# A change to a kernel

A Trainium2 kernel in raw Bass. Each change is traced through the code before it is run; then its result is given, and at the end why.

## The inputs

From the reference program:

~~~python
D_MODEL = 1024
BATCH = 1
SEQ = 256
DEPTH = 2
CONF_WIDTH = 512
CONF_KERNEL = 31
SSM_D_INNER = 1024
SSM_HEADDIM = 64
SSM_HEADS = SSM_D_INNER // SSM_HEADDIM
SSM_GROUPS = 2
SSM_STATE = 128
SSM_CONV = 4
SSM_CHUNK = 128
SSM_XBC = SSM_D_INNER + 2 * SSM_GROUPS * SSM_STATE
ATTN_HEADS = 8
ATTN_HEAD_DIM = 64
ATTN_WIDTH = ATTN_HEADS * ATTN_HEAD_DIM
MOBA_BLOCK = 256
MOBA_TOPK = 3
MOBA_Q_CHUNK = 64
FFN_DENSE = 2816
N_EXPERTS = 8
MOE_TOPK = 2
FFN_EXPERT = 3584
N_BRANCHES = 3
EPS = 1e-6
IN_SPLITS = (2 * CONF_WIDTH, SSM_D_INNER, SSM_XBC, SSM_HEADS, 3 * ATTN_WIDTH, N_BRANCHES * D_MODEL)
IN_WIDTH = 2 * CONF_WIDTH + SSM_D_INNER + SSM_XBC + SSM_HEADS + 3 * ATTN_WIDTH + N_BRANCHES * D_MODEL
kernel_name = 'hybrid_conformer_ssd_moba_moe_block'
~~~

The reference program's inputs, by name, type and shape:

~~~text
x: float32 [1, 256, 1024]
c: float32 [1, 1024]
norm1_w: float32 [2, 1024]
norm2_w: float32 [2, 1024]
ada_w: float32 [2, 1024, 6144]
ada_b: float32 [2, 6144]
w_in: float32 [2, 1024, 8208]
conf_conv_w: float32 [2, 31, 512]
conf_conv_b: float32 [2, 512]
conf_ln_w: float32 [2, 512]
conf_ln_b: float32 [2, 512]
conf_out: float32 [2, 512, 1024]
ssm_conv_w: float32 [2, 4, 1536]
ssm_conv_b: float32 [2, 1536]
ssm_dt_bias: float32 [2, 16]
ssm_A_log: float32 [2, 16]
ssm_D: float32 [2, 16]
ssm_norm_w: float32 [2, 1024]
ssm_out: float32 [2, 1024, 1024]
attn_out: float32 [2, 512, 1024]
mix_out: float32 [2, 1024, 1024]
ffn_w_gate: float32 [1, 1024, 2816]
ffn_w_up: float32 [1, 1024, 2816]
ffn_w_down: float32 [1, 2816, 1024]
moe_router_w: float32 [1, 1024, 8]
moe_router_b: float32 [1, 8]
moe_w_gate: float32 [1, 8, 1024, 3584]
moe_w_up: float32 [1, 8, 1024, 3584]
moe_w_down: float32 [1, 8, 3584, 1024]
final_norm_w: float32 [1024]
~~~

## The kernel

This version passes the check below. Parts that the changes do not touch are left out, as marked.

~~~python
import concourse.bass as bass
from concourse import mybir
from contextlib import ExitStack
P = 128
D_MODEL, SEQ, DEPTH = 1024, 256, 2
KT = D_MODEL // P
TT = SEQ // P
CONF_WIDTH, CONF_TAPS = 512, 31
CT = CONF_WIDTH // P
HEADS_S, GROUPS = 16, 2
DI = 1024
XT = 12
SSM_TAPS = 4
HEADS_A, DH = 8, 64
IN_WIDTH = 8208
DT_COL = 3584
# ... lines 17 to 19 left out
PADC = CONF_TAPS - 1
VAL, GLU, Z, XBC, Q, K, V, GATE = 0, 4, 8, 16, 28, 32, 36, 40
W_CHUNKS = 32
LOOPED = 12
ADA_CHUNKS = 24
ADA_FIRST = 8
SLOTS = 6
ADA_SLOTS = 2
# ... lines 28 to 35 stand in the diff
        order += [("w", l, n) for n in range(W_CHUNKS)]
        order += [("conf", l, a) for a in range(2)] + [("attn", l, a) for a in range(2)]
        order += [("ssm", l, a) for a in range(4)] + [("mix", l, a) for a in range(4)]
        if l == 0:
            for g in range(GD):
                order += [("g", 0, g), ("u", 0, g)] + ([("d", 0, g - 1)] if g else [])
            order += [("d", 0, GD - 1)]
    plan, last, fills, nxt = {}, {}, [0] * SLOTS, 0
    for key in order:
        if key[0] in "gud":
            slot = {"g": 0, "u": 2, "d": 4}[key[0]] + key[2] % 2
        else:
            slot, nxt = nxt % SLOTS, nxt + 1
        fills[slot] += 1
        plan[key] = (slot, fills[slot], last.get(slot))
        last[slot] = key
    return order, plan, last, fills
def trunk(nc, x, c, norm1_w, norm2_w, ada_w, ada_b, w_in, conf_conv_w, conf_conv_b, conf_ln_w, conf_ln_b, conf_out,
          ssm_conv_w, ssm_conv_b, ssm_dt_bias, ssm_A_log, ssm_D, ssm_norm_w, ssm_out, attn_out, mix_out,
          ffn_w_gate, ffn_w_up, ffn_w_down, moe_router_w, moe_router_b, moe_w_gate, moe_w_up, moe_w_down,
          final_norm_w, out):
# ... lines 57 to 62 left out
    with ctx:
        def sb(name, shape, dt=fp32):
            return ctx.enter_context(nc.sbuf_tensor(name, shape, dt))
        def sem(name):
            return ctx.enter_context(nc.semaphore(name))
        ring = sb("ring", [P, SLOTS, 2048])
        proj = sb("proj", [P, 64, SEQ])
        aring = sb("aring", [P, ADA_SLOTS, 2048])
        xT = sb("xT", [P, KT, SEQ])
        hT = sb("hT", [P, KT, SEQ])
        sq = sb("sq", [P, KT, SEQ])
        xc = sb("xc", [P, XT, SEQ])
# ... lines 75 to 77 left out
        b_tm = sb("b_tm", [P, GROUPS, P])
        heads = sb("heads", [P, 1536])
        cbm = sb("cbm", [P, GROUPS, TT, P])
        ident = sb("ident", [P, P])
# ... lines 82 to 86 left out
        pcol = sb("pcol", [P, DEPTH, ROWS])
        cwcol = sb("cwcol", [P, DEPTH, CONF_TAPS * CT])
        swcol = sb("swcol", [P, DEPTH, SSM_TAPS * XT])
        ccol = sb("ccol", [P, KT])
        dcol = sb("dcol", [P, DEPTH, KT])
# ... lines 92 to 99 left out
        dts = sb("dts", [P, 5, TT, HEADS_S])
        acum = sb("acum", [P, TT, HEADS_S])
        dec = sb("dec", [P, 2, HEADS_S])
# ... lines 103 to 107 left out
        ps = ctx.enter_context(nc.psum_tensor("ps", [P, 8, 512], fp32))
        x_in = proj[:, 0:8, :].rearrange("p (t a) n -> p t (a n)", t=TT)
        xs_tm = proj[:, XBC:XBC + 8, :].rearrange("p (t a) n -> p t (a n)", t=TT)
        prev = proj[:, XBC + 8:XBC + 12, :].rearrange("p (g a) n -> p g (a n)", g=GROUPS)
        xdt = proj[:, 0:8, :].rearrange("p (t a) n -> p t (a n)", t=TT)
        xdtd = sq[:, 0:4, :].rearrange("p a n -> p (a n)")
        ao = proj[:, V:V + 4, :]
        ysq = proj[:, Q:Q + 8, :]
        merged = hT
        xg_next = hT
        hm = proj[:, 0:4, :].rearrange("p (b j) n -> p b j n", b=2)
        sil = proj[:, 4:6, :]
        hsm = proj[:, 44:46, 0:P]
        pg_m = proj[:, 6:8, :]
        ysb = proj[:, 8:16, :].rearrange("p (t a) n -> p t (a n)", t=TT)
        xg = proj[:, 16:24, :]
        h_tm = proj[:, 24:32, :].rearrange("p (t a) n -> p t (a n)", t=TT)
        p_m = proj[:, 40:42, :]
# ... lines 126 to 131 stand in the diff
        pT = heads[:, 768:1536].rearrange("p (b n) -> p b n", b=2)
        aacc = proj[:, GATE:GATE + ADA_CHUNKS, :]
        slot_i = sc[:, 0, 0:SEQ].bitcast(i32)
        prow, cwrow, swrow = (v_tm[:, 0:2, 128 * i:128 * i + 128] for i in range(3))
        dall = v_tm[:, 0:2, 384:384 + HEADS_S]
        rt = cdec[:, :, :].rearrange("p a b -> p (a b)")[:, 0:20 * TT * EXPERTS].rearrange(
            "p (i t e) -> p i t e", t=TT, e=EXPERTS)
        gr = xc[:, 0:6, :].rearrange("p (a b) n -> p a b n", a=3)
        full = [sem(f"ring_full{s}") for s in range(SLOTS)]
        x_in_s = sem("x_loaded")
        par_s = [sem(f"params_loaded{l}") for l in range(DEPTH)]
        cst_s = sem("consts_made")
        pcst = sem("pool_step")
        prow_s = sem("param_rows_transposed")
        pcol_s = sem("param_cols_ready")
        ccol_s = sem("c_act_ready")
        xtr_s = sem("x_transposed")
        x_s = sem("x_ready")
        sq_s = sem("norm_squares")
        st_s = sem("norm_sums")
        var_s = sem("norm_var")
# ... lines 153 to 160 stand in the diff
        dtmm_s = sem("dt_mm")
        dtin_s = sem("dt_biased")
        dtexp_s = sem("dt_exp")
        dt_s = sem("dt_ready")
        dtln_s = sem("dt_ln")
        proj_s = sem("proj_mm")
# ... lines 167 to 215 left out
        mg_s = sem("merge_step")
# ... lines 217 to 239 left out
        vst = sem("vector_step")
# ... lines 241 to 270 left out
        def by_size(eng, count, body):
# ... lines 272 to 274 left out
                    return
                with eng.If(count <= SIZES[i]):
                    body(SIZES[i])
                with eng.Else():
                    at(i + 1)
                    eng.nop()
# ... lines 281 to 290 stand in the diff
                if before is not None:
                    sp.wait_ge(*released(before))
                if kind == "w":
                    src, dst = columns(w_in[l], 256 * a + (HEADS_S if 256 * a >= DT_COL else 0), 256), wide(s)
                elif kind == "conf":
                    src, dst = columns(conf_out[l], 512 * a, 512), half(s)
                elif kind == "attn":
                    src, dst = columns(attn_out[l], 512 * a, 512), half(s)
                elif kind == "ssm":
                    src, dst = columns(ssm_out[l], 256 * a, 256), wide(s)
                elif kind == "mix":
                    src, dst = columns(mix_out[l], 256 * a, 256), wide(s)
                elif kind == "g":
                    src, dst = columns(ffn_w_gate[0], 256 * a, 256), wide(s)
                elif kind == "u":
                    src, dst = columns(ffn_w_up[0], 256 * a, 256), wide(s)
                else:
                    src, dst = ffn_w_down[0][256 * a:256 * a + 256, :].rearrange("(j p) n -> p j n", p=P), rows2(s)
                sp.dma_start(dst, src).then_inc(full[s], 16)
            for s in range(6):
                sp.wait_ge(*released(LAST[s]))
            def expert_loads(e, g, b):
                sp.wait_ge(gu_s, e * (2 * GE) + g * 2 + 2 * GD - 2)
                col = g * 256
                sp.dma_start(wide(b), moe_w_gate[ds(e, 1)].rearrange("e (k p) n -> p (e k) n", p=P)[:, :, ds(col, 256)]
                             ).then_inc(full[b], 16)
                sp.dma_start(wide(2 + b), moe_w_up[ds(e, 1)].rearrange("e (k p) n -> p (e k) n", p=P)[:, :, ds(col, 256)]
                             ).then_inc(full[2 + b], 16)
            def expert_down(e, g, b):
                sp.wait_ge(dn_s, e * GE + g + DN0 + GD - 1)
                q = e * GE + g
                sp.dma_start(rows2(4 + b), moe_w_down.rearrange("e r n -> (e r) n")[ds(q * 256, 256), :]
                             .rearrange("(j p) n -> p j n", p=P)).then_inc(full[4 + b], 16)
            with sp.Fori(0, EXPERTS) as e:
# ... lines 325 to 327 left out
                with sp.Fori(1, GE // 2) as i:
# ... lines 329 to 332 left out
            for t in range(TT):
                sp.wait_ge(o_s, 2 * t + 2)
                sp.dma_start(out[0, t * P:(t + 1) * P, :], o_tm[:, t, :]).then_inc(od_s, 16)
            sp.wait_ge(od_s, 16 * TT)
        @block.gpsimd
        def _(pool):
            g = nc.gpsimd
            g.memset(ones[:, :], 1.0).then_inc(pcst, 1)
            g.memset(ident[:, :], 0.0).then_inc(pcst, 1)
# ... lines 342 to 344 left out
            g.affine_select(out=ident[:, :], in_=ident[:, :], compare_op=ALU.not_equal, fill=1.0, base=0,
                            pattern=[[-1, P]], channel_multiplier=1).then_inc(cst_s, 1)
            g.affine_select(out=triu[:, :], in_=ones[:, :], compare_op=ALU.is_ge, fill=0.0, base=0,
                            pattern=[[1, P]], channel_multiplier=-1).then_inc(cst_s, 1)
            g.affine_select(out=striu[:, :], in_=ones[:, :], compare_op=ALU.is_gt, fill=0.0, base=0,
                            pattern=[[1, P]], channel_multiplier=-1).then_inc(cst_s, 1)
            for c0 in (0, 256):
                g.affine_select(out=amask[:, c0:c0 + P], in_=amask[:, c0:c0 + P], compare_op=ALU.is_ge, fill=NEG,
# ... lines 353 to 365 stand in the diff
                return v.rearrange("(m p) -> m p", p=P)
# ... lines 367 to 373 stand in the diff
                yield swrow[0:SSM_TAPS * XT, l, :], ssm_conv_w[l].rearrange("k (m p) -> (k m) p", p=P)
            for l in (layer,):
                yield wdt[:, l, :, :], w_in[l][:, DT_COL:DT_COL + HEADS_S].rearrange("(k p) n -> p k n", p=P)
                yield dtb[:, l, :], ssm_dt_bias[l:l + 1, :].broadcast_to([P, HEADS_S])
                yield alog[:, l, :], ssm_A_log[l:l + 1, :].broadcast_to([P, HEADS_S])
                yield dall[:, l, :], ssm_D[l:l + 1, :].broadcast_to([P, HEADS_S])
            if layer == 0:
# ... lines 381 to 391 stand in the diff
                    last = nc.tensor.transpose(ps[:, m // 2, (m % 2) * SEQ + t * P:(m % 2) * SEQ + (t + 1) * P],
                                               x_in[:, t, m * P:(m + 1) * P], ident[:, :])
# ... lines 394 to 403 stand in the diff
                for k in range(KT):
                    last = mm(ps[:, 2, 0:SEQ], ones[:, :], sq[:, k, :], start=(k == 0), stop=(k == KT - 1))
# ... lines 406 to 412 stand in the diff
                    last = nc.tensor.transpose(ps[:, 3 + q % 2, j * P:(j + 1) * P],
                                               aacc[:, 2 * q + j // 2, (j % 2) * P:(j % 2 + 1) * P], ident[:, :])
                last.then_inc(atr_s, 1)
            def w_chunk(l, n, s, fill):
                pe.wait_ge(full[s], fill)
                for j in range(2):
# ... lines 419 to 422 left out
            def scores(l, h):
                if h >= 2:
                    pe.wait_ge(msk_s, HEADS_A * l + h - 1)
                p0 = DH * (h % 2)
                q, k = proj[p0:p0 + DH, Q + h // 2, :], proj[p0:p0 + DH, K + h // 2, :]
                mm(ps[:, 3 + h % 2, 0:P], q[:, 0:P], k[:, 0:P], start=True, stop=True)
                mm(ps[:, 3 + h % 2, P:P + SEQ], q[:, P:SEQ], k[:, :], start=True, stop=True).then_inc(sc_s, 1)
            def probs_transpose(l, h):
                pe.wait_ge(pr_s, HEADS_A * l + h + 1)
                for i in range(3):
                    last = nc.tensor.transpose(ps[:, 5 + h % 2, i * P:(i + 1) * P], sc[:, h % 2, (0, 1, 2)[i] * P:
                                               ((0, 1, 2)[i] + 1) * P], ident[:, :])
                last.then_inc(ptr_s, 1)
            def pv(l, h):
# ... lines 437 to 439 left out
                c0, p0 = (h // 2) % 2 * SEQ, DH * (h % 2)
                mm(ps[p0:p0 + DH, 7, c0:c0 + SEQ], v_tm[:, 0, h * DH:(h + 1) * DH], pT[:, h % 2, 0:SEQ],
                   start=True, stop=False)
                mm(ps[p0:p0 + DH, 7, c0 + P:c0 + SEQ], v_tm[:, 1, h * DH:(h + 1) * DH], pT[:, h % 2, SEQ:384],
# ... lines 444 to 453 left out
            def y_batch(l, k):
# ... lines 455 to 458 left out
                for r in range(4):
                    h = 4 * hb + r
                    p0, c0 = DH * (h % 2), (r // 2) * SEQ + cc * P
                    dst = ps[p0:p0 + DH, 5 + hb % 2, c0:c0 + P]
                    last = mm(dst, xdt[:, cc, h * DH:(h + 1) * DH], seg[:, k % 2, r, :], start=True, stop=(cc == 0))
                    if cc == 1:
                        last = mm(dst, prev[:, hb // 2, (h % 8) * DH:(h % 8 + 1) * DH], cdec[:, r, :],
                                  start=False, stop=True)
                last.then_inc(y_s, 1)
            def out_pair(l, idx, s, view, kk, cols, rhs):
                pair = 16 * l + idx
                if pair >= 2:
                    pe.wait_ge(mg_s, pair - 1)
# ... lines 472 to 484 left out
            def down(slot, b, n, first, stop):
                for j in range(2):
                    for t in range((n + P - 1) // P):
                        rows = min(P, n - t * P)
                        for hf in range(2):
                            dst = ps[0:rows, 2 + 2 * t + hf, :] if rows > HALF else ps[HALF * hf:HALF * hf + rows, 4, :]
                            last = mm(dst, hm[:, b, j, t * P:t * P + rows],
                                      rows2(slot)[:, j, hf * 512:(hf + 1) * 512],
                                      start=(first and j == 0), stop=(stop and j == 1))
                last.then_inc(dn_s, 1)
            for l in range(DEPTH):
                if l == 0:
                    for q in range(ADA_FIRST // 2):
                        ada_transpose(0, q)
                norm_sums(2 * l)
                for t in range(TT):
                    for k in range(KT):
                        if t == 0:
                            pe.wait_ge(h_s, 2 * KT * l + k + 1)
                        last = mm(ps[:, 2, 256 + t * HEADS_S:256 + (t + 1) * HEADS_S], hT[:, k, t * P:(t + 1) * P],
                                  wdt[:, l, k, :], start=(k == 0), stop=(k == KT - 1))
# ... lines 506 to 516 left out
                pe.wait_ge(cv_s, CV0 + (l + 1) * CT * CONF_TAPS)
                for k in range(CT):
                    last = mm(ps[:, 2, 0:SEQ], ones[:, :], cacc[:, k, :], start=(k == 0), stop=(k == CT - 1))
# ... lines 520 to 523 left out
                if l == 0:
                    for q in range(ADA_FIRST // 2, ADA_CHUNKS // 2):
                        ada_transpose(0, q)
                    pe.wait_ge(ared_s, ADA_CHUNKS // 2)
# ... lines 528 to 610 left out
                pe.wait_ge(mg_s, 16 * l + 12)
# ... lines 612 to 616 left out
                if l == 0:
# ... lines 618 to 632 left out
                    pe.wait_ge(hm_s, HM0 + 2 * GD)
# ... lines 634 to 674 left out
            with pe.Fori(0, EXPERTS) as e:
# ... lines 676 to 678 left out
                def small_expert():
# ... lines 680 to 689 left out
                    def group_down(gi, b, tiles, groups, first, stop):
                        pe.wait_ge(hm_s, tiles + HM0)
                        nc.tensor.transpose(ps[:, 4 + b, 0:P], hsm[:, b, :], ident[:, :]).then_inc(ht_s, 1)
# ... lines 693 to 747 left out
                def prepare(n):
# ... lines 749 to 751 left out
                    for st in range(slot_tiles):
                        for t in range(TT):
                            last = nc.tensor.transpose(ps[:, 6, st * SEQ + t * P:st * SEQ + (t + 1) * P],
                                                       pg_m[:, t, st * P:(st + 1) * P], ident[:, :])
# ... lines 756 to 769 left out
            norm_sums(2 * DEPTH)
            pe.wait_ge(h_s, (2 * DEPTH + 1) * KT)
            for t in range(TT):
                for m in range(KT):
                    last = nc.tensor.transpose(ps[:, 4 + 2 * t + m // 4, (m % 4) * P:(m % 4 + 1) * P],
                                               hT[:, m, t * P:(t + 1) * P], ident[:, :])
# ... lines 776 to 778 left out
        def _(act):
            a_ = nc.scalar.activation
            steps = [0]
            def then_wait(ins):
                steps[0] += 1
                ins.then_inc(ast, 1)
                act.wait_ge(ast, steps[0])
# ... lines 786 to 793 stand in the diff
                act.wait_ge(var_s, ni + 1)
                a_(rs[:, 1, :], rs[:, 0, :], ACT.Sqrt).then_inc(sd_s, 1)
            def shift(ni, factor, shift_cols):
                for m in range(KT):
                    act.wait_ge(nx_s, KT * ni + m + 1)
                    a_(hT[:, m, :], sq[:, m, :], ACT.Identity, bias=shift_cols[:, m:m + 1],
                       scale=factor[:, m:m + 1]).then_inc(h_s, 1)
            def evac(l, n):
                act.wait_ge(proj_s, W_CHUNKS * l + n + 1)
                a_(proj[:, 2 * n:2 * n + 2, :], ps[:, n % 2, :].rearrange("p (a b) -> p a b", a=2),
                   ACT.Copy).then_inc(ev_s, 1)
            def evac_y(n):
                if n == HALF:
                    for hf in range(2):
                        last = a_(ysb[0:HALF, 0, hf * 512:(hf + 1) * 512], ps[HALF * hf:HALF * (hf + 1), 2, :], ACT.Copy)
                    last.then_inc(ye_s, 1)
                    return
                for t in range((n + P - 1) // P):
                    rows = min(P, n - t * P)
                    for hf in range(2):
                        src = ps[0:rows, 2 + 2 * t + hf, :] if rows > HALF else ps[HALF * hf:HALF * hf + rows, 4, :]
                        last = a_(ysb[0:rows, t, hf * 512:(hf + 1) * 512], src, ACT.Copy)
                last.then_inc(ye_s, 1)
            for l in range(DEPTH):
# ... lines 818 to 820 left out
                a_(dts[:, 1, :, :], dts[:, 1, :, :], ACT.Exp, scale=-1.0).then_inc(dtexp_s, 1)
                a_(alog[:, l, :], alog[:, l, :], ACT.Exp).then_inc(dtexp_s, 1)
                act.wait_ge(dtexp_s, 2 * l + 2)
                a_(dts[:, 2, :, :], dts[:, 1, :, :], ACT.Ln, bias=1.0).then_inc(dtln_s, 1)
# ... lines 825 to 827 left out
                a_(proj[:, GLU:GLU + CT, :], proj[:, GLU:GLU + CT, :], ACT.Sigmoid).then_inc(sig_s, 1)
                for n in range(4, 17):
                    evac(l, n)
                for q in range(3):
                    act.wait_ge(xv_s, 3 * l + q + 1)
                    a_(xc[:, 4 * q:4 * q + 4, :], xc[:, 4 * q:4 * q + 4, :], ACT.Silu).then_inc(xsil_s, 1)
                evac(l, 17)
                a_(proj[:, Z:Z + 8, :], proj[:, Z:Z + 8, :], ACT.Silu).then_inc(zs_s, 1)
                act.wait_ge(cx_s, l + 1)
                a_(csq[:, :, :], cacc[:, :, :], ACT.Square).then_inc(csq_s, 1)
# ... lines 838 to 843 left out
                a_(b_tm[:, :, :], ps[:, 7, 0:SEQ].rearrange("p (a b) -> p a b", a=2), ACT.Copy).then_inc(xse_s, 1)
                act.wait_ge(acs_s, l + 1)
                a_(dec[:, 1, :], dec[:, 0, :], ACT.Exp).then_inc(dcy_s, 1)
                evac(l, 19)
                act.wait_ge(cvr_s, l + 1)
                a_(rs[:, 1, :], rs[:, 0, :], ACT.Sqrt).then_inc(csd_s, 1)
# ... lines 850 to 854 left out
                def lmat_exp(k):
# ... lines 856 to 858 left out
                    a_(seg[:, k % 2, :, :], seg[:, k % 2, :, :], ACT.Exp).then_inc(ls_s, 1)
                for i in range(12):
# ... lines 861 to 870 left out
                    if i == 0:
                        for t in range(TT):
                            act.wait_ge(vt_s, 2 * l + t + 1)
                            a_(v_tm[:, t, :], ps[:, 5 + t, :], ACT.Copy).then_inc(vtm_s, 1)
                    if 1 <= i <= 4:
                        for h in (2 * i - 2, 2 * i - 1):
                            act.wait_ge(ptr_s, HEADS_A * l + h + 1)
                            a_(pT[:, h % 2, :], ps[:, 5 + h % 2, 0:384], ACT.Copy).then_inc(pte_s, 1)
                    if i == 4:
                        for g in range(GROUPS):
                            act.wait_ge(stt_s, 2 * l + g + 1)
                            a_(prev[:, g, :], ps[:, 5 + g, :], ACT.Copy).then_inc(prev_s, 1)
# ... lines 883 to 887 left out
                for g in range(GROUPS):
                    act.wait_ge(yz_s, 4 * l + 2 * g + 2)
                    a_(ysq[:, 4 * g:4 * g + 4, :], proj[:, Z + 4 * g:Z + 4 * g + 4, :], ACT.Square).then_inc(gsq_s, 1)
                act.wait_ge(gv_s, l + 1)
                a_(gr[:, 1, :, :], gr[:, 0, :, :], ACT.Sqrt).then_inc(gsd_s, 1)
                norm(2 * l + 1)
                shift(2 * l + 1, acolw[:, 1, :], modc[:, 24:32])
                if l == 0:
                    for T in range(2 * GD):
                        act.wait_ge(gu_s, T + 1)
                        a_(sil[:, T % 2, :], ps[:, T % 2, 0:SEQ], ACT.Silu).then_inc(sil_s, 1)
                    act.wait_ge(dn_s, DN0 + GD)
# ... lines 900 to 906 left out
            a_(rt[:, 8, :, 1:2], rt[:, 8, :, 0:1], ACT.Exp).then_inc(rx_s, 1)
            act.wait_ge(rk_s, 2)
            with act.Fori(0, EXPERTS) as e:
                count = act.value_load(cnt[0:1, ds(e, 1)], min_val=0, max_val=SEQ)
                def expert(n):
                    if n == HALF:
                        with act.Fori(0, GE // 2) as i:
                            for b in range(2):
                                act.wait_ge(gu_s, e * (2 * GE) + i * 4 + 2 * GD + 2 * b + 2)
                                for j in range(2):
                                    a_(sil[:, b, HALF * j:HALF * (j + 1)], ps[:, b, HALF * j:HALF * (j + 1)],
                                       ACT.Silu).then_inc(sil_s, 1)
                        act.wait_ge(dn_s, e * GE + DN0 + GD + GE)
                        evac_y(n)
                        return
                    with act.Fori(0, GE) as i:
                        for j in range(2):
                            act.wait_ge(gu_s, e * (2 * GE) + i * 2 + 2 * GD + j + 1)
                            a_(sil[:, j, 0:n], ps[:, j, 0:n], ACT.Silu).then_inc(sil_s, 1)
                    act.wait_ge(dn_s, e * GE + DN0 + GD + GE)
                    evac_y(n)
                by_size(act, count, expert)
            norm(2 * DEPTH)
            for m in range(KT):
                act.wait_ge(nx_s, KT * 2 * DEPTH + m + 1)
                a_(hT[:, m, :], sq[:, m, :], ACT.Copy, scale=pcol[:, 0, R_FN + m:R_FN + m + 1]).then_inc(h_s, 1)
            for q in range(2 * TT):
                act.wait_ge(fin_s, q + 1)
                a_(o_tm[:, q // 2, (q % 2) * 512:(q % 2 + 1) * 512], ps[:, 4 + q, :], ACT.Copy).then_inc(o_s, 1)
        @block.vector
        def _(dve):
            v = nc.vector
            steps = [0]
            def then_wait(ins):
                steps[0] += 1
                ins.then_inc(vst, 1)
                dve.wait_ge(vst, steps[0])
            for s, n in ((ev_s, 2), (cv_s, CV0), (hm_s, HM0), (dn_s, DN0), (cf_s, CF0)):
                dve.sem_inc(s, n)
# ... lines 946 to 978 stand in the diff
                    v.tensor_reduce(modc[:, 4 * q:4 * q + 4], ps[:, 3 + q % 2, :].rearrange("p (a b) -> p a b", a=4),
                                    AX.X, ALU.add).then_inc(ared_s, 1)
                dve.wait_ge(ared_s, ADA_CHUNKS // 2 * l + q1)
                c0, c1 = 4 * q0, 4 * q1
                then_wait(v.tensor_tensor(modc[:, c0:c1], modc[:, c0:c1], pcol[:, l, R_ADA + c0:R_ADA + c1], ALU.add))
            def factor(l, part):
                s0, w0 = (8, R_N1) if part == 0 else (32, R_N2)
                then_wait(v.scalar_tensor_tensor(acolw[:, part, :], modc[:, s0:s0 + KT], 1.0,
                                                 pcol[:, l, w0:w0 + KT], ALU.add, ALU.mult))
            def rms(ni):
                dve.wait_ge(st_s, ni + 1)
                v.tensor_scalar(rs[:, 0, :], ps[:, 2, 0:SEQ], 1.0 / D_MODEL, EPS, ALU.mult, ALU.add).then_inc(var_s, 1)
                dve.wait_ge(sd_s, ni + 1)
                then_wait(v.reciprocal(rs[:, 2, :], rs[:, 1, :]))
                for m in range(KT):
                    v.tensor_tensor(sq[:, m, :], xT[:, m, :], rs[:, 2, :], ALU.mult).then_inc(nx_s, 1)
            def head_scores(l, h):
# ... lines 996 to 999 left out
                v.scalar_tensor_tensor(sc[:, b, :], ps[:, 3 + b, 0:384], DH ** -0.5, amask[:, :],
                                       ALU.mult, ALU.add).then_inc(msk_s, 1)
                dve.wait_ge(msk_s, n + 1)
                v.reduce_max(smx[:, b, 0, 0:1], sc[:, b, 0:P], AX.X)
                then_wait(v.reduce_max(smx[:, b, 0, 1:2], sc[:, b, P:384], AX.X))
                v.tensor_scalar(smx[:, b, 1, :], smx[:, b, 0, :], -1.0, None, ALU.mult).then_inc(mx_s, 1)
            def head_probs(l, h):
                b, n = h % 2, HEADS_A * l + h
                dve.wait_ge(ex_s, n + 1)
                then_wait(v.reciprocal(smx[:, b, 3, :], smx[:, b, 2, :]))
# ... lines 1010 to 1020 left out
            def lmat(l, k):
                hb, cc = k // 2, k % 2
                dve.wait_ge(ls_s, 8 * l + k + 1)
                if cc:
                    v.tensor_tensor(cdec[:, :, :], cdec[:, :, :], bc(xc[:, 10 + hb // 2, P:SEQ], 4), ALU.mult)
                v.tensor_tensor(seg[:, k % 2, :, :], seg[:, k % 2, :, :], bc(cbm[:, hb // 2, cc, :], 4),
                                ALU.mult).then_inc(lm_s, 1)
            def y_out(l, hb):
                dve.wait_ge(y_s, 8 * l + 2 * hb + 2)
                for j in range(2):
                    m = 2 * hb + j
                    last = v.scalar_tensor_tensor(xc[:, m, :], xc[:, m, :], dcol[:, l, m:m + 1],
                                                  ps[:, 5 + hb % 2, j * SEQ:(j + 1) * SEQ], ALU.mult, ALU.add)
                then_wait(last)
                z = proj[:, Z + 2 * hb:Z + 2 * hb + 2, :]
                v.tensor_tensor(z, xc[:, 2 * hb:2 * hb + 2, :], z, ALU.mult).then_inc(yz_s, 1)
            def residual(l, idx, first_col):
                for j in range(2):
                    m = 2 * idx + j
                    last = v.scalar_tensor_tensor(xT[:, m, :], ps[:, idx % 2, j * SEQ:(j + 1) * SEQ],
# ... lines 1041 to 1050 stand in the diff
                dve.wait_ge(dtmm_s, l + 1)
                then_wait(v.tensor_tensor(dts[:, 0, :, :], ps[:, 2, 256:288].rearrange("p (a b) -> p a b", a=2),
                                          bc(dtb[:, l, :], TT), ALU.add))
                then_wait(v.tensor_scalar(dts[:, 3, :, :], dts[:, 0, :, :], -1.0, None, ALU.mult))
                v.tensor_tensor(dts[:, 1, :, :], dts[:, 0, :, :], dts[:, 3, :, :], ALU.max).then_inc(dtin_s, 1)
                dve.wait_ge(dtln_s, l + 1)
# ... lines 1057 to 1065 stand in the diff
                    v.memset(cpad[:, :, 0:PADC], 0.0)
                then_wait(v.tensor_tensor(cpad[:, :, PADC:], proj[:, VAL:VAL + CT, :], proj[:, GLU:GLU + CT, :], ALU.mult))
                for m in range(CT):
                    v.tensor_scalar(cacc[:, m, :], cpad[:, m, 0:SEQ], cwcol[:, l, m:m + 1],
                                    pcol[:, l, R_CB + m:R_CB + m + 1], ALU.mult, ALU.add).then_inc(cv_s, 1)
                C0 = CV0 + l * CT * CONF_TAPS
                with dve.Fori(1, CONF_TAPS) as k:
                    for m in range(CT):
# ... lines 1074 to 1082 stand in the diff
                        sh = SSM_TAPS - 1 - tap
                        for m in range(4 * q, 4 * q + 4):
                            w = swcol[:, l, tap * XT + m:tap * XT + m + 1]
                            if sh == 0:
                                last = v.tensor_scalar(xc[:, m, :], proj[:, XBC + m, :], w,
                                                       pcol[:, l, R_SB + m:R_SB + m + 1], ALU.mult, ALU.add)
                            else:
                                last = v.scalar_tensor_tensor(xc[:, m, sh:], proj[:, XBC + m, 0:SEQ - sh], w,
                                                              xc[:, m, sh:], ALU.mult, ALU.add)
                        if sh < SSM_TAPS - 1:
                            then_wait(last)
                    last.then_inc(xv_s, 1)
                dve.wait_ge(cm_s, l + 1)
# ... lines 1096 to 1103 stand in the diff
                then_wait(v.tensor_copy(acum[:, :, :], ps[:, 2, 336:368].rearrange("p (a b) -> p a b", a=2)))
                v.tensor_tensor(dec[:, 0, :], ps[:, 2, 368:384], acum[:, 0, :], ALU.subtract).then_inc(acs_s, 1)
                dve.wait_ge(cvar_s, l + 1)
                v.tensor_scalar(rs[:, 0, :], ps[:, 2, 0:SEQ], 1.0 / CONF_WIDTH, EPS, ALU.mult, ALU.add).then_inc(cvr_s, 1)
                dve.wait_ge(csd_s, l + 1)
                then_wait(v.reciprocal(rs[:, 2, :], rs[:, 1, :]))
                v.tensor_tensor(cacc[:, :, :], cacc[:, :, :], bc(rs[:, 2, :], CT), ALU.mult).then_inc(cn_s, 1)
# ... lines 1111 to 1114 left out
                for i in range(1, 5):
# ... lines 1116 to 1119 left out
                    if i == 1:
                        for t in range(TT):
                            last = v.tensor_tensor(xdt[:, t, :].rearrange("p (h d) -> p h d", d=DH),
                                                   xs_tm[:, t, :].rearrange("p (h d) -> p h d", d=DH),
                                                   dts[:, 3, t, :].unsqueeze(2).broadcast_to([P, HEADS_S, DH]), ALU.mult)
                        then_wait(last)
                        dve.wait_ge(dcy_s, l + 1)
                        v.tensor_tensor(xdtd.rearrange("p (h d) -> p h d", d=DH),
                                        xdt[:, 0, :].rearrange("p (h d) -> p h d", d=DH),
                                        dec[:, 1, :].unsqueeze(2).broadcast_to([P, HEADS_S, DH]), ALU.mult).then_inc(xd_s, 1)
# ... lines 1130 to 1139 left out
                for idx in range(4):
                    dve.wait_ge(om_s, 16 * l + idx + 1)
                    v.tensor_tensor(merged[:, 2 * idx:2 * idx + 2, :], ps[:, idx % 2, :].rearrange("p (a b) -> p a b", a=2),
                                    proj[:, GATE + 2 * idx:GATE + 2 * idx + 2, :], ALU.mult).then_inc(mg_s, 1)
                dve.wait_ge(gst_s, l + 1)
                v.tensor_scalar(gr[:, 0, :, :], ps[:, 7, :].rearrange("p (a b) -> p a b", a=2), 1.0 / 512, EPS,
                                ALU.mult, ALU.add).then_inc(gv_s, 1)
                dve.wait_ge(gsd_s, l + 1)
                then_wait(v.reciprocal(gr[:, 2, :, :], gr[:, 1, :, :]))
                for m in range(KT):
                    last = v.scalar_tensor_tensor(proj[:, Z + m, :], proj[:, Z + m, :], pcol[:, l, R_SN + m:R_SN + m + 1],
                                                  gr[:, 2, m // 4, :], ALU.mult, ALU.mult)
                last.then_inc(gn_s, 1)
                for idx, g0 in [(i, GATE + 16) for i in range(4)] + [(i, GATE + 8) for i in range(4)]:
                    n = 4 + idx + (4 if g0 == GATE + 8 else 0)
                    dve.wait_ge(om_s, 16 * l + n + 1)
                    g = proj[:, g0 + 2 * idx:g0 + 2 * idx + 2, :]
                    then_wait(v.tensor_tensor(g, ps[:, idx % 2, :].rearrange("p (a b) -> p a b", a=2), g, ALU.mult))
                    v.tensor_tensor(merged[:, 2 * idx:2 * idx + 2, :], merged[:, 2 * idx:2 * idx + 2, :], g,
                                    ALU.add).then_inc(mg_s, 1)
                for idx in range(4):
                    dve.wait_ge(om_s, 16 * l + 12 + idx + 1)
                    last = residual(l, idx, 16)
                    last.then_inc(mg_s, 1)
                dve.wait_ge(mg_s, 16 * (l + 1))
                dve.sem_inc(x_s, 1)
                rms(2 * l + 1)
                if l == 0:
                    for T in range(2 * GD):
                        g = T // 2
                        dve.wait_ge(sil_s, T + 1)
# ... lines 1171 to 1178 stand in the diff
                                               ALU.mult, ALU.add).then_inc(cf_s, 1)
                    dve.wait_ge(cf_s, CF0 + KT)
                    dve.sem_inc(x_s, 1)
                    modulation(1, 0, ADA_CHUNKS // 2)
            R = [rt[:, i, :, :] for i in range(20)]
            dve.wait_ge(lg_s, 1)
            then_wait(v.tensor_tensor(R[0], ps[:, 0, 0:16].rearrange("p (a b) -> p a b", a=2), bc(rb[:, :], TT), ALU.add))
            then_wait(v.tensor_scalar(R[1], bc(slot_f[:, 0:EXPERTS], TT), -1.0, float(EXPERTS), ALU.mult, ALU.add))
            logits = R[0]
            for pick, (m_, mask_) in enumerate(((2, 10), (3, 11))):
                then_wait(v.tensor_reduce(rt[:, m_, :, 0:1], logits, AX.X, ALU.max))
                then_wait(v.tensor_tensor(R[4], logits, rt[:, m_, :, 0:1].broadcast_to([P, TT, EXPERTS]), ALU.is_equal))
                then_wait(v.tensor_tensor(R[5], R[4], R[1], ALU.mult))
                then_wait(v.tensor_reduce(rt[:, 6, :, 0:1], R[5], AX.X, ALU.max))
                then_wait(v.tensor_tensor(R[mask_], R[1], rt[:, 6, :, 0:1].broadcast_to([P, TT, EXPERTS]), ALU.is_equal))
                if pick == 0:
                    then_wait(v.scalar_tensor_tensor(R[7], R[10], NEG, logits, ALU.mult, ALU.add))
                    logits = R[7]
            v.tensor_tensor(R[12], R[10], R[11], ALU.add).then_inc(mk_s, 1)
            v.tensor_tensor(rt[:, 8, :, 0:1], rt[:, 3, :, 0:1], rt[:, 2, :, 0:1], ALU.subtract).then_inc(re_s, 1)
            dve.wait_ge(rx_s, 1)
            then_wait(v.tensor_scalar(rt[:, 8, :, 2:3], rt[:, 8, :, 1:2], 1.0, None, ALU.add))
            then_wait(v.reciprocal(rt[:, 8, :, 3:4], rt[:, 8, :, 2:3]))
            then_wait(v.tensor_tensor(rt[:, 8, :, 4:5], rt[:, 8, :, 1:2], rt[:, 8, :, 3:4], ALU.mult))
            then_wait(v.tensor_tensor(R[13], R[10], rt[:, 8, :, 3:4].broadcast_to([P, TT, EXPERTS]), ALU.mult))
            then_wait(v.tensor_tensor(R[14], R[11], rt[:, 8, :, 4:5].broadcast_to([P, TT, EXPERTS]), ALU.mult))
            then_wait(v.tensor_tensor(gate9[:, :, 0:EXPERTS], R[13], R[14], ALU.add))
            dve.wait_ge(cum_s, 1)
            v.tensor_copy(cntf[0:1, 0:EXPERTS], ps[0:1, 1, 16:24])
            then_wait(v.scalar_tensor_tensor(R[15], ps[:, 1, 0:16].rearrange("p (a b) -> p a b", a=2), 1.0, R[12],
                                             ALU.add, ALU.mult))
            v.tensor_copy(cnt[:, :], cntf[:, :]).then_inc(rk_s, 1)
            v.tensor_scalar(key9[:, :, 0:EXPERTS], R[15], -1.0, None, ALU.add).then_inc(rk_s, 1)
# ... lines 1212 to 1221 left out
            with dve.Fori(0, EXPERTS) as e:
# ... lines 1223 to 1287 left out
                for m in range(KT):
                    dve.wait_ge(c_s, e * PER + C1 + 2 + KT + m)
                    v.scalar_tensor_tensor(xT[:, m, :], ps[:, 6 + (m + 1) % 2, 0:SEQ], modc[:, 40 + m:41 + m],
                                           xT[:, m, :], ALU.mult, ALU.add).then_inc(cf_s, 1)
            dve.wait_ge(cf_s, CF0 + C1 + PER * EXPERTS)
            dve.sem_inc(x_s, 1)
# ... lines 1294 to 1312 left out
~~~

## The check

Each version is built for the chip and then run in the instruction-level simulator with its race detector on. The run must end, and the outputs must be finite and agree with the reference within bounds. A version can fail by a data race, a semaphore race, a deadlock, NaN or inf, wrong values, a read of memory that it has not written, or a refusal by the build. The simulator fills memory that was never written with NaN and refuses most reads of bytes that still belong to an earlier tile. The race detector takes semaphore waits and drains, with what follows from them, as order. Queue order serves between TensorE's matmuls and transposes, except in the row-tile case below; on another engine it does not order a compute instruction's write after an earlier compute instruction's read, whatever the distance. It also counts as data races, when nothing orders them, two engines on one PSUM bank and 32-partition quadrant, reads included; two matmuls from different row tiles of one tiling mode into one bank and quadrant; and two Pool instructions in which different Q7 cores both read or both write the same 16 partitions, the cores being counted from each operand's start partition. A wait on an engine's compute instruction covers its earlier compute instructions. Most reads of SBUF or PSUM bytes last written under another tensor's name are refused, padding included.

## Change 1, to the kernel above

~~~diff
--- before.py
+++ after.py
@@ -28,8 +28,8 @@
 HALF = 64
 SIZES = (HALF, 128, 160, 192, 256)
 GD, GE = FFN_DENSE // 256, FFN_EXPERT // 256
-R_N1, R_N2, R_ADA, R_CB, R_LW, R_LB, R_SB, R_SN, R_FN, R_C = 0, 8, 16, 64, 68, 72, 76, 88, 96, 104
-ROWS = 112
+R_N1, R_N2, R_ADA, R_CB, R_LW, R_LB, R_SB, R_SN, R_FN = 0, 8, 16, 64, 68, 72, 76, 88, 96
+ROWS = 104
 def ring_plan():
     order = []
     for l in range(DEPTH):
@@ -126,6 +126,10 @@
         pgT = proj[:, 42:44, :]
         o_tm = proj[:, 48:56, :].rearrange("p (t a) n -> p t (a n)", t=TT)
         csq = cpad[:, :, 0:SEQ]
+        crow = b_tm[0:KT, 0, :]
+        ada_first = ([aring[:, i, :] for i in range(ADA_SLOTS)]
+                     + [proj[:, 8 * i:8 * i + 8, :].rearrange("p a n -> p (a n)") for i in range(1, 5)]
+                     + [xc[:, 0:8, :].rearrange("p a n -> p (a n)"), aring[:, 0, :]])
         seg = heads[:, 0:1024].rearrange("p (b r n) -> p b r n", b=2, r=4)
         cdec = heads[:, 1024:1536].rearrange("p (r n) -> p r n", r=4)
         sc = heads[:, 0:768].rearrange("p (b n) -> p b n", b=2)
@@ -153,8 +157,13 @@
         sd_s = sem("norm_sd")
         nx_s = sem("normed_tiles")
         h_s = sem("h_ready")
+        c_in_s = sem("c_loaded")
+        ctr_s = sem("c_transposed")
+        afirst = [sem(f"ada_first_loaded{i}") for i in range(ADA_FIRST)]
         afull = [sem(f"ada_ring_full{s}") for s in range(ADA_SLOTS)]
         aacc_s = sem("ada_partial_ready")
+        apool_s = sem("ada_partial_ready_pool")
+        pstep = sem("pool_ada_step")
         atr_s = sem("ada_transposed")
         ared_s = sem("ada_reduced")
         mod_s = sem("mod_ready")
@@ -281,10 +290,17 @@
             at(0)
         @block.sync
         def _(sp):
-            sp.dma_start(x_in[:, 0, :], x[0, 0:P, :]).then_inc(x_in_s, 16)
-            sp.dma_start(x_in[:, 1, :], x[0, P:2 * P, :]).then_inc(x_in_s, 16)
             def columns(w, col, width):
                 return w[:, col:col + width].rearrange("(k p) n -> p k n", p=P)
+            sp.dma_start(crow, c[0].rearrange("(m p) -> m p", p=P)).then_inc(c_in_s, 16)
+            for a in range(ADA_FIRST):
+                if a == 4:
+                    sp.dma_start(x_in[:, 0, :], x[0, 0:P, :]).then_inc(x_in_s, 16)
+                    sp.dma_start(x_in[:, 1, :], x[0, P:2 * P, :]).then_inc(x_in_s, 16)
+                if a == ADA_FIRST - 1:
+                    sp.wait_ge(aacc_s, 1)
+                sp.dma_start(ada_first[a].rearrange("p (k n) -> p k n", k=KT), columns(ada_w[0], 256 * a, 256)
+                             ).then_inc(afirst[a], 16)
             for key in ORDER:
                 kind, l, a = key
                 s, _, before = PLAN[key]
@@ -353,13 +369,36 @@
                                 base=0, pattern=[[-1, P]], channel_multiplier=1).then_inc(cst_s, 1)
             g.tensor_copy(slot_f[:, :], slot_i[:, :]).then_inc(cst_s, 1)
             g.memset(cpad[:, :, :], 0.0).then_inc(cst_s, 1)
-            for n in range(DEPTH * ADA_CHUNKS):
-                l, a = n // ADA_CHUNKS, n % ADA_CHUNKS
-                if n >= ADA_SLOTS:
-                    pool.wait_ge(aacc_s, n - ADA_SLOTS + 1)
-                g.dma_start(aring[:, n % ADA_SLOTS, :].rearrange("p (k n) -> p k n", k=KT),
+            def ada_load(n):
+                i = n - ADA_FIRST
+                l, a, slot = n // ADA_CHUNKS, n % ADA_CHUNKS, (n + 1) % ADA_SLOTS
+                if i < ADA_SLOTS:
+                    pool.wait_ge(aacc_s, (2, ADA_FIRST)[i])
+                else:
+                    pool.wait_ge(apool_s, i - ADA_SLOTS + 1)
+                g.dma_start(aring[:, slot, :].rearrange("p (k n) -> p k n", k=KT),
                             ada_w[l][:, 256 * a:256 * a + 256].rearrange("(k p) n -> p k n", p=P)
-                            ).then_inc(afull[n % ADA_SLOTS], 16)
+                            ).then_inc(afull[slot], 16)
+            steps = 0
+            for n in range(ADA_FIRST, ADA_FIRST + ADA_SLOTS):
+                ada_load(n)
+            pool.wait_ge(ccol_s, 1)
+            for n in range(ADA_FIRST, DEPTH * ADA_CHUNKS):
+                a, slot = n % ADA_CHUNKS, (n + 1) % ADA_SLOTS
+                if n == ADA_CHUNKS:
+                    pool.wait_ge(mg_s, 12)
+                pool.wait_ge(afull[slot], 16 * ((n - ADA_FIRST) // ADA_SLOTS + 1))
+                w = aring[:, slot, :].rearrange("p (k n) -> p k n", k=KT)
+                last = g.tensor_tensor(w, w, ccol[:, :].unsqueeze(2).broadcast_to([P, KT, 256]), ALU.mult)
+                for half_k in (4, 2, 1):
+                    last.then_inc(pstep, 1)
+                    steps += 1
+                    pool.wait_ge(pstep, steps)
+                    dst = w[:, 0:half_k, :] if half_k > 1 else aacc[:, a, :].unsqueeze(1)
+                    last = g.tensor_tensor(dst, w[:, 0:half_k, :], w[:, half_k:2 * half_k, :], ALU.add)
+                last.then_inc(apool_s, 1)
+                if n + ADA_SLOTS < DEPTH * ADA_CHUNKS:
+                    ada_load(n + ADA_SLOTS)
         CONSTS = 7
         def param_loads(layer):
             def rows(v):
@@ -367,7 +406,7 @@
             for l in (layer,):
                 for src, r in ((norm1_w[l], R_N1), (norm2_w[l], R_N2), (ada_b[l], R_ADA), (conf_conv_b[l], R_CB),
                                (conf_ln_w[l], R_LW), (conf_ln_b[l], R_LB), (ssm_conv_b[l], R_SB),
-                               (ssm_norm_w[l], R_SN), (final_norm_w, R_FN), (c[0], R_C)):
+                               (ssm_norm_w[l], R_SN), (final_norm_w, R_FN)):
                     v = rows(src)
                     yield prow[r:r + v.shape[0], l, :], v
                 yield cwrow[0:CONF_TAPS * CT, l, :], conf_conv_w[l].rearrange("k (m p) -> (k m) p", p=P)
@@ -381,11 +420,13 @@
                 return
             yield rw[:, :, :], moe_router_w[0].rearrange("(k p) n -> p k n", p=P)
             yield rb[:, :], moe_router_b[0:1, :].broadcast_to([P, EXPERTS])
-        N_PARAMS = [16, 16 + 2]
+        N_PARAMS = [15, 15 + 2]
         @block.tensor
         def _(pe):
             mm = nc.tensor.matmul
             pe.wait_ge(cst_s, CONSTS)
+            pe.wait_ge(c_in_s, 16)
+            nc.tensor.transpose(ps[:, 7, 0:KT], crow, ident[0:KT, 0:KT]).then_inc(ctr_s, 1)
             pe.wait_ge(x_in_s, 32)
             for m in range(KT):
                 for t in range(TT):
@@ -394,10 +435,10 @@
             last.then_inc(xtr_s, 1)
             for l in range(DEPTH):
                 pe.wait_ge(par_s[l], 16 * N_PARAMS[l])
-                nc.tensor.transpose(ps[:, 4 + l, 0:ROWS], prow[0:ROWS, l, :], ident[0:ROWS, 0:ROWS])
-                nc.tensor.transpose(ps[:, 4 + l, 128:128 + CONF_TAPS * CT], cwrow[0:CONF_TAPS * CT, l, :],
+                nc.tensor.transpose(ps[:, 5 + l, 0:ROWS], prow[0:ROWS, l, :], ident[0:ROWS, 0:ROWS])
+                nc.tensor.transpose(ps[:, 5 + l, 128:128 + CONF_TAPS * CT], cwrow[0:CONF_TAPS * CT, l, :],
                                     ident[0:CONF_TAPS * CT, 0:CONF_TAPS * CT])
-                nc.tensor.transpose(ps[:, 4 + l, 256:256 + SSM_TAPS * XT], swrow[0:SSM_TAPS * XT, l, :],
+                nc.tensor.transpose(ps[:, 5 + l, 256:256 + SSM_TAPS * XT], swrow[0:SSM_TAPS * XT, l, :],
                                     ident[0:SSM_TAPS * XT, 0:SSM_TAPS * XT]).then_inc(prow_s, 1)
             def norm_sums(ni):
                 pe.wait_ge(sq_s, ni + 1)
@@ -406,7 +447,10 @@
                 last.then_inc(st_s, 1)
             def ada_transpose(l, q):
                 n = ADA_CHUNKS // 2 * l + q
-                pe.wait_ge(aacc_s, ADA_CHUNKS * l + 2 * q + 2)
+                if l == 0 and 2 * q < ADA_FIRST:
+                    pe.wait_ge(aacc_s, 2 * q + 2)
+                else:
+                    pe.wait_ge(apool_s, ADA_CHUNKS * l + 2 * q + 2 - ADA_FIRST)
                 if n >= 2:
                     pe.wait_ge(ared_s, n - 1)
                 for j in range(4):
@@ -786,8 +830,9 @@
             for l in range(DEPTH):
                 for dst, src in param_loads(l):
                     act.dma_start(dst, src).then_inc(par_s[l], 16)
-            act.wait_ge(pcol_s, 1)
-            a_(ccol[:, :], pcol[:, 0, R_C:R_C + KT], ACT.Silu).then_inc(ccol_s, 1)
+                if l == 0:
+                    act.wait_ge(ctr_s, 1)
+                    a_(ccol[:, :], ps[:, 7, 0:KT], ACT.Silu).then_inc(ccol_s, 1)
             def norm(ni):
                 act.wait_ge(x_s, ni + 1)
                 a_(sq[:, :, :], xT[:, :, :], ACT.Square).then_inc(sq_s, 1)
@@ -946,33 +991,25 @@
             v.memset(key9[:, :, EXPERTS:EXPERTS + 1], -1.0)
             v.memset(gate9[:, :, EXPERTS:EXPERTS + 1], 0.0)
             then_wait(v.memset(cntf[:, :], 0.0))
-            dve.wait_ge(xtr_s, 1)
-            for b in range(4):
-                last = v.tensor_copy(xT[:, 2 * b:2 * b + 2, :], ps[:, b, :].rearrange("p (a b) -> p a b", a=2))
-            last.then_inc(x_s, 1)
-            for l in range(DEPTH):
-                dve.wait_ge(prow_s, l + 1)
-                v.tensor_copy(pcol[:, l, :], ps[:, 4 + l, 0:ROWS])
-                v.tensor_copy(cwcol[:, l, :], ps[:, 4 + l, 128:128 + CONF_TAPS * CT])
-                v.tensor_copy(swcol[:, l, :], ps[:, 4 + l, 256:256 + SSM_TAPS * XT]).then_inc(pcol_s, 1)
-                dve.wait_ge(par_s[l], 16 * N_PARAMS[l])
-                for hh in range(2):
-                    p0 = DH * hh
-                    v.tensor_copy(dcol[p0:p0 + DH, l, :], dall[p0:p0 + DH, l, hh:HEADS_S:2])
             dve.wait_ge(ccol_s, 1)
             def bc(ap, n):
                 return ap.unsqueeze(1).broadcast_to([P, n, ap.shape[-1]])
-            def ada_chunk(l, a):
-                n = ADA_CHUNKS * l + a
-                dve.wait_ge(afull[n % ADA_SLOTS], 16 * (n // ADA_SLOTS + 1))
-                w = aring[:, n % ADA_SLOTS, :].rearrange("p (k n) -> p k n", k=KT)
-                then_wait(v.tensor_scalar(aacc[:, a, :], w[:, 0, :], ccol[:, 0:1], None, ALU.mult))
-                for k in range(1, KT):
-                    ins = v.scalar_tensor_tensor(aacc[:, a, :], w[:, k, :], ccol[:, k:k + 1], aacc[:, a, :],
-                                                 ALU.mult, ALU.add)
-                    if k < KT - 1:
-                        then_wait(ins)
-                ins.then_inc(aacc_s, 1)
+            def ada_pair(a):
+                for k in range(KT):
+                    for i in (a, a + 1):
+                        w = ada_first[i].rearrange("p (k n) -> p k n", k=KT)[:, k, :]
+                        if k == 0:
+                            dve.wait_ge(afirst[i], 16)
+                            ins = v.tensor_scalar(aacc[:, i, :], w, ccol[:, 0:1], None, ALU.mult)
+                        else:
+                            dve.wait_ge(vst, steps[0] - (0 if i > a and k == KT - 1 else 1))
+                            ins = v.scalar_tensor_tensor(aacc[:, i, :], w, ccol[:, k:k + 1], aacc[:, i, :],
+                                                         ALU.mult, ALU.add)
+                        if k < KT - 1:
+                            steps[0] += 1
+                            ins.then_inc(vst, 1)
+                        else:
+                            ins.then_inc(aacc_s, 1)
             def modulation(l, q0, q1):
                 for q in range(q0, q1):
                     dve.wait_ge(atr_s, ADA_CHUNKS // 2 * l + q + 1)
@@ -1041,10 +1078,25 @@
                                                   modc[:, first_col + m:first_col + m + 1], xT[:, m, :],
                                                   ALU.mult, ALU.add)
                 return last
+            ada_pair(0)
+            ada_pair(2)
+            dve.wait_ge(xtr_s, 1)
+            for b in range(4):
+                last = v.tensor_copy(xT[:, 2 * b:2 * b + 2, :], ps[:, b, :].rearrange("p (a b) -> p a b", a=2))
+            last.then_inc(x_s, 1)
+            ada_pair(4)
+            ada_pair(6)
+            for l in range(DEPTH):
+                dve.wait_ge(prow_s, l + 1)
+                v.tensor_copy(pcol[:, l, :], ps[:, 5 + l, 0:ROWS])
+                v.tensor_copy(cwcol[:, l, :], ps[:, 5 + l, 128:128 + CONF_TAPS * CT])
+                v.tensor_copy(swcol[:, l, :], ps[:, 5 + l, 256:256 + SSM_TAPS * XT]).then_inc(pcol_s, 1)
+                dve.wait_ge(par_s[l], 16 * N_PARAMS[l])
+                for hh in range(2):
+                    p0 = DH * hh
+                    v.tensor_copy(dcol[p0:p0 + DH, l, :], dall[p0:p0 + DH, l, hh:HEADS_S:2])
             for l in range(DEPTH):
                 if l == 0:
-                    for a in range(ADA_FIRST):
-                        ada_chunk(0, a)
                     modulation(0, 0, ADA_FIRST // 2)
                 factor(l, 0)
                 rms(2 * l)
@@ -1057,9 +1109,6 @@
                 then_wait(v.scalar_tensor_tensor(dts[:, 3, :, :], dts[:, 0, :, :], 0.0, dts[:, 2, :, :], ALU.max, ALU.add))
                 v.scalar_tensor_tensor(dts[:, 4, :, :], dts[:, 3, :, :], -1.0, bc(alog[:, l, :], TT),
                                        ALU.mult, ALU.mult).then_inc(dt_s, 1)
-                if l == 0:
-                    for a in range(ADA_FIRST, 14):
-                        ada_chunk(0, a)
                 dve.wait_ge(sig_s, l + 1)
                 if l:
                     dve.wait_ge(cvar_s, l)
@@ -1074,9 +1123,6 @@
                         dve.wait_ge(cv_s, k * CT + C0 + m + 1 - CT)
                         v.scalar_tensor_tensor(cacc[:, m, :], cpad[:, m, ds(k, SEQ)], cwcol[:, l, ds(k * CT + m, 1)],
                                                cacc[:, m, :], ALU.mult, ALU.add).then_inc(cv_s, 1)
-                if l == 0:
-                    for a in range(14, 21):
-                        ada_chunk(0, a)
                 for q in range(3):
                     dve.wait_ge(ev_s, 2 + W_CHUNKS * l + XBC // 2 + 2 * q + 2)
                     for tap in range(SSM_TAPS - 1, -1, -1):
@@ -1096,8 +1142,6 @@
                 then_wait(v.tensor_scalar(rs[:, 2, :], ps[:, 2, 0:SEQ], 1.0 / CONF_WIDTH, None, ALU.mult))
                 v.tensor_tensor(cacc[:, :, :], cacc[:, :, :], bc(rs[:, 2, :], CT), ALU.subtract).then_inc(cx_s, 1)
                 if l == 0:
-                    for a in range(21, ADA_CHUNKS):
-                        ada_chunk(0, a)
                     modulation(0, ADA_FIRST // 2, ADA_CHUNKS // 2)
                 factor(l, 1)
                 dve.wait_ge(ac_s, l + 1)
@@ -1171,8 +1215,6 @@
                         dve.wait_ge(dn_s, g + 1)
                         v.tensor_tensor(hm[:, g % 2, T % 2, :], sil[:, T % 2, :], ps[:, T % 2, SEQ:2 * SEQ],
                                         ALU.mult).then_inc(hm_s, 1)
-                        for a in range(ADA_CHUNKS * T // (2 * GD), ADA_CHUNKS * (T + 1) // (2 * GD)):
-                            ada_chunk(1, a)
                     for m in range(KT):
                         dve.wait_ge(c_s, m + 1)
                         v.scalar_tensor_tensor(xT[:, m, :], ps[:, 6 + m % 2, 0:SEQ], modc[:, 40 + m:41 + m], xT[:, m, :],
~~~

### Trace

1. The hunks, in order.
 - Constants: `R_C` is dropped and `ROWS` goes from 112 to 104.
 - Views: `crow` on `b_tm`; `ada_first`, eight buffers on `aring`, `proj[8:40]`, `xc[0:8]` and `aring` slot 0 again.
 - Semaphores: `c_in_s`, `ctr_s`, eight `afirst`, `apool_s`, `pstep`.
 - SP: loads `crow`, chunks 0 to 3, `x_in`, chunks 4 to 6, then chunk 7 after `aacc_s >= 1`.
 - Pool: computes chunks 8 to 47, with its own ring waits.
 - Params: one row source fewer, so `N_PARAMS` is 15 and 17.
 - PE: transposes `crow` into bank 7; parameter transposes move from banks 4, 5 to 5, 6; `ada_transpose` waits on `aacc_s` or `apool_s`.
 - ACT: `ccol` comes from bank 7, between the two layers' parameter loads.
 - DVE: `ada_pair` replaces `ada_chunk`; two pairs now come before the `xT` copy; the other `ada_chunk` calls are removed.

2. `crow` is 8 partitions by 128. SP writes it, and PE waits `c_in_s >= 16` and `cst_s >= 7` before transposing into `ps[:, 7, 0:8]`. ACT waits `ctr_s >= 1` and writes `ccol` [P, 8]. The identity slice is 8 by 8, so the shapes agree. The later ACT write of `b_tm` comes after this chain. `pcol` has 104 rows, and `R_FN + 8 = 104` fits exactly.

3. Does any `ada_first` buffer collide with another? `x_in` is `proj[0:8]`, the four chunk buffers end at `proj` tile 39, and `aacc` starts at 40. Chunk 6 has `xc[0:8]`. Chunk 7 reuses `aring` slot 0, loaded after `sp.wait_ge(aacc_s, 1)`. The first `aacc_s` increment sits on chunk 0's k = 7 instruction, and a wait on it covers chunk 0's earlier reads. No collision. The `evac` writes to `proj[8:40]` need `hT`, which needs `modulation(0, 0, 4)`, hence all eight chunks.

4. `ada_pair(a)` from step count S: at k = 0 the two writes give S+1 and S+2. At k = 1, i = a waits `S+2-1 = S+1`, its own predecessor; then the count is S+3 and i = a+1 waits S+2. At k = 7 the count is S+14; i = a waits S+13 and, with no new step, i = a+1 waits S+14. Each read-after-write of `aacc` has its wait, the last one included.

5. Pool ring: n = 8 uses slot 1 and waits `aacc_s >= 2`, after chunk 1's reads. n = 9 uses slot 0 and waits `aacc_s >= 8`, after chunk 7's reads. n = 10 waits `apool_s >= 1`, chunk 8 done. The fill waits are 16 for n = 8 and 9, 32 for n = 10, and 320 for n = 47 (slot 0, twentieth fill). These counts match the loads.

6. Pool arithmetic: the multiply and the three halving adds each wait on `pstep` before the next one. Operands are SBUF fp32 and start at partition 0. The destination equals the first input exactly, so no shifted overlap arises. The last add writes `aacc[:, a, :]` as [P, 1, 256], the same shape as `w[:, 0:1, :]`. The final ring reload is issued after `apool_s` of the same slot. Legal, as GpSimd touches no PSUM here.

7. Layer 1 writes to `aacc` overlay the layer 0 gates. `pool.wait_ge(mg_s, 12)` follows the 4 + 8 merge increments, each of which closes a gate read. `ada_transpose(1, 0)` waits `apool_s >= 24 + 2 - 8 = 18`, which is chunks 8 to 25. `ada_transpose(0, 4)` waits 2, which is chunks 8 and 9. Both are right.

8. Deadlock? Pool makes all constants before `ada_load(8)`. PE then makes `ctr_s`, ACT makes `ccol_s`, DVE makes `aacc_s` 1 and 2, SP sends chunk 7, and `ada_load(9)` gets 8 after `ada_pair(6)`. Beyond the constants and `crow`, DVE's `xtr_s` wait needs only `x_in`, loaded before chunk 4. No cycle appears in the printed lines.

9. PSUM at the start. PE transposes `x` into `ps[:, m // 2, ...]`, m = 0 to 7, so banks 0 to 3, then increments `xtr_s`. DVE copies them out with `ps[:, b, :]` for b = 0 to 3. `ada_transpose(0, q)` writes `ps[:, 3 + q % 2, ...]`, so q = 0 writes all 512 columns of bank 3. What orders the b = 3 copy before that write?
 - In the old code the copy preceded `ada_chunk(0, 0)` on DVE, so `aacc_s >= 2` implied the copy.
 - Now DVE runs `ada_pair(0)` and `ada_pair(2)` first, which bring `aacc_s` to 4, and only then `dve.wait_ge(xtr_s, 1)` and the four copies.
 - PE at q = 0 waits `aacc_s >= 2`, met before any copy; at n = 0 it has no `ared_s` wait.
 - The other PE waits in between are `par_s[0]` and `par_s[1]`, fed by ACT's DMAs. ACT waits only on `ctr_s` among them, not on `x_s`.
 - PE's first wait that depends on `x_s` is `sq_s` in `norm_sums(0)`, after all four `ada_transpose` calls.
 So the write of bank 3 by PE and its read by DVE are unordered.

10. Is it harmful as well as formal? If PE goes first, `xT` tiles 6 and 7 take ada partials. The Trainium skill's PSUM page says that TensorE writing and VectorE reading one bank and quadrant together raises a collision and spoils the read, so the pair must be guarded by bank. Slow parameter loads may hide the overlap in time, but they supply no order.

11. Remaining banks: q = 1 writes bank 4, no longer used by the parameters. q = 2 writes bank 3 again but waits `aacc_s >= 6`, which follows the copy. DVE reads banks 5 and 6 after `prow_s`; PE's first printed uses of those banks come long after `h_s`. Bank 7 is read by ACT before `ccol_s`. These hold.

12. Weighing: shapes, ring counts, Pool steps and liveness hold. The single fault is the missing order between the `xT` copy of bank 3 and `ada_transpose(0, 0)`, present on every schedule. The detector should report a data race in bank 3 near the start.

Verdict before the run: it fails with a data race (chance of passing: 6 in 100).

### Result

The version failed with a data race.

~~~text
PsumBankConflict: PSUM bank conflict (core 0): PE WRITE(ps) and the earlier DVE READ(ps) both use PSUM bank 3, partitions 0-31, and nothing orders them: the earlier instruction is DVE instruction #39 and engine PE is only synchronized with DVE instructions through #19.
Prior Instruction I-6178 : DVE TensorCopy out=[dt.float32@xT_set+1536:[[2048, 128], [1, 512]]] in=[dt.float32@ps_set+1536:[[4096, 128], [1, 512]]]  update:S[x_ready]++1
Current Instruction I-882 :  PE Matmult wait:S[ada_partial_ready]>=2 out=[dt.float32@ps_set+1536:[[4096, 128], [1, 128]]] in=[dt.float32@ident_set:[[128, 128], [1, 128]], dt.float32@proj_set+10240:[[16384, 128], [1, 128]]] start_tensor_calc=True stop_tensor_calc=True is_transpose=True tile_size=(128, 128) tile_position=(0, 0) 
~~~

## Trying a fix

Step 9 found this. The message pairs DVE #39, the `TensorCopy` out of `ps` bank 3 that carries `x_ready` (`x_s`) ++1, with PE `I-882`, which waits only for `ada_partial_ready` (`aacc_s`) >= 2. That reaches DVE #19, before the copies. The repair must supply copy-before-write order.

~~~diff
--- before.py
+++ after.py
@@ -448,4 +448,6 @@
             def ada_transpose(l, q):
                 n = ADA_CHUNKS // 2 * l + q
+                if n == 0:
+                    pe.wait_ge(x_s, 1)
                 if l == 0 and 2 * q < ADA_FIRST:
                     pe.wait_ge(aacc_s, 2 * q + 2)
~~~

`x_s` is raised by the b = 3 copy, so a wait for 1 before `ada_transpose(0, 0)` orders all four copies first. No count changes. The copies need `xtr_s`, which PE has already raised, and chunks 0 to 3, so no cycle appears. Later increments of `x_s` come after the counted one on DVE. The remaining risk is a fault in the Pool path or in left-out lines that relied on `aacc_s` coming from DVE. Chance of passing: 82 in 100.

The patched version passed the check.

The run confirms that the missing order was the only fault the check finds; it was not run on a chip. The wait cures it: `x_s` is raised by the b = 3 copy, the one access in question. PE's first ada transposes can no longer overlap `ada_pair(2)` or the copies. No other printed place needs the same wait, and the remaining hunks were tested only together.

## Why change 1 failed

The deciding rule is the check's own: two engines on one PSUM bank and 32-partition quadrant are a data race unless a wait or a drain, or what follows from them, orders them. The Trainium skill's PSUM page agrees that such pairs must be guarded by bank and quadrant, of which guarding by bank is the simple version.

Before the change the four copies stood ahead of `ada_chunk(0, 0)` on DVE, so a wait for that chunk's `aacc_s` increment covered them as well. On a chip an overlap raises `PSUM_COLLISION` and spoils the read. How often the timing brings this about was not measured.

The trace in hindsight. Step 9 decided it, and the run bore it out.

Step 6 has one false phrase: "The destination equals the first input exactly". That holds for the multiply and the adds at `half_k` 4 and 2; the last add writes `aacc[:, a, :]` and reads `w`. The verdict does not depend on it.

The recounted values 20 fills, 320, 18 and S+14 stand. The patched version keeps every hunk of the change, which settles the doubts of steps 3, 5, 7 and 8 for the simulator only. Step 11's remark on the later uses of banks 5 and 6 rested partly on left-out lines.

To carry over. When work is moved ahead of a PSUM evacuation on one engine, check every wait on a semaphore which that work increments: a wait that used to imply the evacuation may now be met before it, leaving the next writer of the bank unordered.
